# A change to a kernel

A Trainium2 kernel in raw Bass. Each change is traced through the code before it is run; then its result is given, and at the end why.

## The inputs

From the reference program:

~~~python
D_MODEL = 1024
BATCH = 1
SEQ = 256
DEPTH = 2
POOL_GROUPS = 4
POOL_GROUP_DIM = 128
POOL_WIDTH = POOL_GROUPS * POOL_GROUP_DIM
POOL_WINDOWS = (2, 4, 8, 16)
LRU_HEADS = 10
LRU_HEAD_DIM = 128
LRU_WIDTH = LRU_HEADS * LRU_HEAD_DIM
CONV_WIDTH = 4
LRU_C = 8.0
D_FF = 2816
EPS = 1e-6
IN_WIDTH = POOL_WIDTH + 2 * LRU_WIDTH + 2 * D_MODEL
GRID_W = 64
CTX_LEN = 256
N_MIXERS = 2
RMS_EPS = 1e-6
RW_HEAD = 64
RW_WIDTH = D_MODEL
RW_HEADS = RW_WIDTH // RW_HEAD
W_LORA = 64
A_LORA = 64
RW_IN_COLS = 4 * RW_WIDTH + 2 * (W_LORA + A_LORA)
RW_MIX_COLS = 3 * RW_WIDTH + 2 * (W_LORA + A_LORA)
GN_EPS = 64e-5
DA_HEADS = 8
DA_HEAD = 64
DA_VHEAD = 2 * DA_HEAD
DA_QW = DA_HEADS * 2 * DA_HEAD
DA_VW = DA_HEADS * DA_VHEAD
DA_GW = DA_VW
DA_IN_COLS = 2 * DA_QW + DA_VW + DA_GW
SUBLN_EPS = 1e-5
ROPE_THETA = 10000.0
ROPE_FREQS = DA_HEAD // 4
Q_BLOCK = 128
N_A = (DEPTH + 1) // 2
N_B = DEPTH // 2
_drawn_inputs = setup_inputs
def setup_inputs(seed=0):
    out = dict(first_inputs(seed))
    for name, value in second_inputs(seed + 1).items():
        if name != "x":
            out[name + "_2"] = value
    return out
def setup_inputs(seed=0):
    import zlib
    import numpy as np
    out = dict(_drawn_inputs(seed))
    spreads = {}
    factors = {'norm_ffn1': 4.375,
     'norm_mix': 3.768,
     'pool_b': 6.376,
     'conv_b': 3.109,
     'lru_b_a': 8.0,
     'lru_b_x': 8.0,
     'norm_ffn2': 5.512,
     'final_norm': 2.673,
     'norm_g_2': 6.323,
     'rw_w2_2': 64.0,
     'rw_a0_2': 6.805,
     'rw_a2_2': 7.511,
     'rw_ka_2': 2.861,
     'rw_gn_g_2': 64.0,
     'rw_gn_b_2': 64.0,
     'da_qn_2': 64.0,
     'da_kn_2': 64.0,
     'da_lam_2': 5.321,
     'da_subln_2': 64.0,
     'rw_kk_2': 8.0}
    for name, (base, spread) in spreads.items():
        noise = np.random.default_rng([zlib.crc32(name.encode()), seed]).standard_normal(out[name].shape)
        drawn = base * np.exp(spread * noise) if base else spread * noise
        out[name] = jnp.asarray(drawn.astype(out[name].dtype))
    for name, factor in factors.items():
        out[name] = (out[name] * factor).astype(out[name].dtype)
    return out
~~~

## The kernel

This version passes the check below. Parts that the changes do not touch are left out, as marked.

~~~python
import math
import numpy as np
import concourse.bass as bass
from concourse import mybir
F32 = mybir.dt.float32
ALU = mybir.AluOpType
ACT = mybir.ActivationFunctionType
AX_X = mybir.AxisListType.X
P = 128
D = 1024
DC = D // P
T = 256
# ... lines 13 to 24 left out
BANKS = 8
# ... lines 26 to 29 left out
def columns(*sizes):
    at, n = {}, 0
    for name, size in sizes:
        at[name] = n
# ... lines 34 to 37 left out
HEAD = 64
PAIRS = D // (2 * HEAD)
LORA = 64
T2 = 2 * T
GN_EPS = 64e-5
DECAY = math.exp(-0.5)
CHUNK = 64
STEPS = T2 // CHUNK
LEVELS = 6
GROUPS = STEPS // 2
# ... lines 48 to 57 left out
MOD_CHUNKS = 4
# ... lines 59 to 63 left out
def constants():
# ... lines 65 to 67 left out
    table = {
# ... lines 69 to 71 left out
        "earlier": np.tile(i[:, None] < i[None, :], (2, 1)),
        "writes_before": np.tile(np.concatenate([i[:, None] < i[None, :], i[:, None] <= i[None, :]], 1), (2, 1)),
# ... lines 74 to 92 left out
    table.update(rope_turn=np.kron(np.eye(2), turn), rope_cos=np.tile(np.cos(angle), (2, 1)),
                 rope_sin=np.tile(np.sin(angle), (2, 1)))
# ... lines 95 to 98 left out
    def __init__(self, after=None, turns=1, banks=range(BANKS)):
        self.after, self.turns, self.banks = after, turns, list(banks)
# ... lines 101 to 179 left out
def scan_side_tiles(q):
    pair, g = divmod(q, GROUPS)
# ... lines 182 to 237 left out
class Semaphores:
    def __init__(self, nc):
        new = nc.alloc_semaphore
# ... lines 241 to 271 left out
        self.mixed = new("mixed")
        self.lora_in = new("lora_in")
        self.kk_scaled = new("kk_scaled")
        self.kk_squared = new("kk_squared")
        self.wa_ready = new("wa_ready")
        self.kk_inverse = new("kk_inverse")
# ... lines 278 to 283 stand in the diff
        self.o_squared = new("o_squared")
        self.y_ready = new("y_ready")
        self.reversed_ready = new("reversed_ready")
        self.out_squared = new("out_squared")
        self.squared = new("squared")
# ... lines 289 to 295 left out
        self.gram_full = new("gram_full")
        self.stack_full = new("stack_full")
# ... lines 298 to 309 left out
class Arena:
    def __init__(self, whole, at=0):
        self.whole, self.at = whole, at
        self.size = whole.shape[1]
    def take(self, *shape):
        n = math.prod(shape)
        assert self.at + n <= self.size, (self.at, n, self.size)
        part = self.whole[:, self.at:self.at + n]
        self.at += n
        if len(shape) == 2:
            return part.rearrange("p (a b) -> p a b", a=shape[0])
        if len(shape) == 3:
            return part.rearrange("p (a b c) -> p a b c", a=shape[0], b=shape[1])
        if len(shape) == 4:
            return part.rearrange("p (a b c d) -> p a b c d", a=shape[0], b=shape[1], c=shape[2])
        return part
class Chain:
# ... lines 327 to 330 left out
    def __call__(self, ins):
        self.n += 1
        ins.then_inc(self.sem, 1)
# ... lines 334 to 336 left out
        self.nc, self.pe, self.ring, self.psum, self.s = nc, pe, ring, psum, s
# ... lines 338 to 375 left out
def build(nc, weights, ada_in, x_in, p1_in, lam_in, const_in, ctx_in, p2_in, c_in, lora_in, lam_vec_in, out):
    s = Semaphores(nc)
    psum = nc.alloc_psum_tensor("psum", [P, BANKS, 512], F32)
    ring = nc.alloc_sbuf_tensor("ring", [P, RING, SLOT_TILES * P], F32)
    arena = nc.alloc_sbuf_tensor("arena", [P, 42900], F32)
    keep = Arena(arena)
    const = keep.take(C_COLS)
    def c_view(name):
        return const[:, C_AT[name]:C_AT[name] + CONST[name].shape[1]]
# ... lines 385 to 396 left out
    s_state = keep.take(2, HEAD)
# ... lines 398 to 401 left out
    inv_count = c_view("inv_count").rearrange("p (g t) -> p g t", g=PG)
    first = Arena(arena, keep.at)
    x = first.take(DC, T)
    rms = first.take(T)
    rstd = first.take(T)
    xg = first.take(DC, T)
    sq = first.take(DC, T)
    second = Arena(arena, first.at)
    ta, tb, sa = first.take(2, T), first.take(2, T), first.take(2, T)
    u_pad = first.take(2, PAD + T)
    mixer = Arena(arena, first.at)
    hidden = first.take(FC, T)
# ... lines 414 to 421 left out
    scr = mixer.take(4, T)
    ada = mixer.take(2, DC, P)
    ada_c = mixer.take(DC, P)
    ada_sums = mixer.take(MOD_CHUNKS, 2, P)
    mod_flat = mod.rearrange("p l m c -> p (l m c)")
# ... lines 427 to 439 stand in the diff
    kk_buf, kk_sq = on_h.take(T2), on_h.take(T2)
    on_ring = Arena(ring.rearrange("p a b -> p (a b)"))
    ar = on_ring.take(2, 2, STEPS, 2 * CHUNK)
    bk = on_ring.take(2, 2, STEPS, 2 * CHUNK)
    v_rev = on_ring.take(2, CHUNK + T2)
    prod = on_ring.take(STEPS, CHUNK + 1), second.take(STEPS, CHUNK + 1)
    scan_at = second.at
    z_buf = second.take(1, P)
    on_counts = Arena(arena, C_AT["inv_count"])
    xi, t1 = on_counts.take(4, P), on_counts.take(4, P)
    ltm = second.take(4, P)
    yi = second.take(2, 4, P)
    shift_at = second.at
# ... lines 453 to 458 stand in the diff
    shift_pad = Arena(arena, shift_at).take(2, 2, T + 2)
    flat_v = rkv.rearrange("p a b -> p (a b)")
    k_all = rkv[:, 0:DC, :]
    v_tok = rkv[:, DC:2 * DC, :].rearrange("p h (c e) -> p h c e", c=4)
    q_all, g_all = (rkv[:, (4 + i) * 4:(5 + i) * 4, :].rearrange("p a b -> p (a b)").rearrange("p (h t) -> p h t", t=T)
# ... lines 464 to 466 left out
    attn = Arena(arena, x_at).take(DA_HEADS, T)
    on_scan = Arena(arena, scan_at)
    squares, norms, v_feat = on_scan.take(2, T2), on_scan.take(2, T2), on_scan.take(2, T2)
# ... lines 470 to 476 left out
    ps_t1, ps_x, ps_y = ([psum[:, 3 + jj, i * 2 * P:(i + 1) * 2 * P].rearrange("p (u t) -> p u t", u=2)
                          for jj in range(2)] for i in (0, 0, 1))
    def half(tile, jj):
        return tile[:, 2 * jj:2 * jj + 2, :].rearrange("p u (b t) -> p (u b) t", t=CHUNK)
    def inverse_step(q, level, jj):
        before = q * (2 * LEVELS - 1) + 1
# ... lines 483 to 485 left out
    with nc.Block() as block:
        @block.sync
        def _(sp):
            for dst, src in ((x, x_in), (const, const_in), (p1, p1_in), (lam, lam_in[:, 0:LAYERS * LH]),
                             (final_gain, lam_in[:, LAYERS * LH:]), (p2, p2_in), (c_vecs, c_in), (lam_vec[0:HEAD, :], lam_vec_in)):
                sp.dma_start(dst, src).then_inc(s.loaded, 16)
# ... lines 492 to 498 left out
            sp.dma_start(lora_w, lora_in).then_inc(s.context_loaded, 16)
# ... lines 500 to 503 left out
            sp.wait_ge(s.os_full, STEPS * PAIRS)
# ... lines 505 to 514 left out
        def _(pe):
# ... lines 516 to 518 left out
            def mean_square(order_name, base):
                out_ = st.bank(order_name)
# ... lines 521 to 524 left out
            with pe.Fori(0, LAYERS) as lay:
# ... lines 526 to 528 left out
                def modulation(i):
                    pe.wait_ge(s.mod_summed, (lay * 3 * DC + (i + 1) * MOD_CHUNKS) * 2)
                    out_ = st.bank(("mod", i), 2 * MOD_CHUNKS)
# ... lines 532 to 586 left out
            bank = st.bank(("rw", "mean_square"), T2)
# ... lines 588 to 591 left out
            for i, m in enumerate((4 * DC, 4 * DC + 1, *range(3 * DC), *range(3 * DC, 4 * DC))):
                st.product(("rw_in", m), [h2[:, kc, :] for kc in range(DC)], n=T2,
                           ready=(s.h_ready, 0) if i == 0 else None)
            assert st.k == SECOND_A_TILES
            st.finish(SECOND_A_SLOTS)
            st.start(SCAN)
            st.all_banks_empty(SCAN)
            same_head, identity = c_view("same_head"), c_view("identity")
# ... lines 600 to 606 stand in the diff
            ps_s = psum[:, 2, 0:P].rearrange("p (u t) -> p u t", u=2)
            def turned(q):
                pair, g = divmod(q, GROUPS)
                b = pair % 2
                out_ = st.bank(("bk_turned", q), 512)
                for u in range(4):
                    jj, d = divmod(u, 2)
                    mm = nc.tensor.transpose(out_[:, u * P:(u + 1) * P], bk[:, b, d, 2 * g + jj, :], identity)
                mm.then_inc(s.bank_full, 1)
                out_ = st.bank(("v_turned", q), 512)
                for u in range(4):
                    jj, d = divmod(u, 2)
                    at = (2 * g + jj) * CHUNK
                    if d == 0:
                        at += (2 * DC + pair) * T2 - CHUNK
                        src = flat_v[:, at:at + 2 * CHUNK]
                    else:
                        src = v_rev[:, b, at:at + 2 * CHUNK]
                    mm = nc.tensor.transpose(out_[:, u * P:(u + 1) * P], src, identity)
                mm.then_inc(s.bank_full, 1)
            def side(q):
                pair, g = divmod(q, GROUPS)
                for name in scan_side_tiles(q):
# ... lines 630 to 633 left out
                    out_ = st.bank(name, T2)
                    if kind == "kv":
                        pe.wait_ge(s.gram_taken, q + 1)
                        pe.wait_ge(s.act_taken, SCAN.taken(("v_turned", q)))
                        for u in range(4):
                            jj, d = divmod(u, 2)
                            for h in range(2):
                                mm = mm_(out_[halves[h], u * HEAD:(u + 1) * HEAD], gram_at(q % 2, jj, d, h)[HEAD:P, 0:CHUNK],
                                         uv[HEAD:P, q % 2, u, h * HEAD:(h + 1) * HEAD], start=True, stop=True)
                    elif kind == "kk_norm":
# ... lines 644 to 652 stand in the diff
                    elif kind == "o_var":
                        pe.wait_ge(s.o_squared, n + 1)
                        mm = mm_(out_, mean_of_head, kk_sq, start=True, stop=True)
                    elif kind == "bonus":
                        pe.wait_ge(s.bonus_in, n + 1)
                        mm = mm_(out_, same_head, tmp2, start=True, stop=True)
                    mm.then_inc(s.bank_full, 1)
            def scan_step(q, jj, stage):
                pair, g = divmod(q, GROUPS)
                b, par, step = pair % 2, q % 2, 2 * g + jj
                k = 2 * q + jj
                units = [(d, h) for d in range(2) for h in range(2)]
                if stage == "z":
# ... lines 666 to 668 left out
                    for d, h in units:
                        mm = mm_(ps_z[halves[h], d, :], ar[halves[h], b, d, step, 0:CHUNK], s_state[halves[h], d, :],
                                 start=True, stop=True)
                    mm.then_inc(s.z_full, 1)
                elif stage == "u":
                    pe.wait_ge(s.z_taken, k + 1)
                    for d, h in units:
                        mm = mm_(ps_u[h][:, d, :], yi[halves[h], par, 2 * jj + d, h * HEAD:(h + 1) * HEAD],
                                 z_buf[halves[h], 0, d * HEAD:(d + 1) * HEAD], start=True, stop=True)
                    mm.then_inc(s.u_full, 1)
                else:
                    pe.wait_ge(s.u_taken, k + 1)
                    for d, h in units:
                        cols = slice(h * HEAD, (h + 1) * HEAD)
                        o_ = ps_o[halves[h], d, :]
                        mm_(o_, s_state[halves[h], d, :], ar[halves[h], b, d, step, CHUNK:], start=True, stop=False)
                        mm_(o_, uv[:, par, 2 * jj + d, cols], gram_at(par, jj, d, h)[:, CHUNK:], start=False, stop=True)
                        mm = mm_(ps_s[halves[h], d, :], bk_t[:, par, 2 * jj + d, cols], uv[:, par, 2 * jj + d, cols],
# ... lines 687 to 693 stand in the diff
                pieces = [(jj, stage) for jj in range(2) for stage in ("z", "u", "os")] if q >= 1 else []
                def piece():
                    if pieces:
                        scan_step(q - 1, *pieces.pop(0))
                if q == PAIRS * GROUPS:
# ... lines 699 to 702 left out
                pair, g = divmod(q, GROUPS)
                b, par = pair % 2, q % 2
                if g == 0:
                    pe.wait_ge(s.pair_ready, 2 * pair + 2)
                    pe.wait_ge(s.reversed_ready, pair + 1)
# ... lines 708 to 725 stand in the diff
                        pe.wait_ge(s.xy_updated, inverse_step(q, level - 1, jj))
                        for u in (2 * jj, 2 * jj + 1):
                            mm = mm_(ps_t1[jj][:, u % 2, :], ltm[:, u, :], xi[:, u, :], start=True, stop=True)
                        mm.then_inc(s.t1_full, 1)
                    piece()
                    for jj in range(2):
                        pe.wait_ge(s.t1_masked, masked_step(q, level, jj))
                        for u in (2 * jj, 2 * jj + 1):
                            y_, t_ = yi[:, par, u, :], t1[:, u, :]
                            mm = mm_(ps_y[jj][:, u % 2, :], t_, y_, start=True, stop=True)
                            if level < LEVELS - 1:
                                mm = mm_(ps_x[jj][:, u % 2, :], y_, t_, start=True, stop=True)
# ... lines 738 to 740 left out
            for q in range(PAIRS * GROUPS + 1, (PAIRS + 1) * GROUPS):
# ... lines 742 to 745 left out
            for m in range(DC):
                st.product(("rw_out", m), [gate[:, kc, :] for kc in range(DC)], n=T2,
                           ready=(s.y_ready, 0) if m == 0 else None)
            bank = st.bank(("da", "mean_square"), T2)
            for kc in range(DC):
                pe.wait_ge(s.out_squared, kc + 1)
                mm = mm_(bank, mean_of_d, sq2[:, kc, :], start=(kc == 0), stop=(kc == DC - 1))
            mm.then_inc(s.bank_full, 1)
            for no, (kind, x_all, n) in enumerate((("k", k_all, T2), ("q", q_all, T))):
                for h in range(DA_HEADS + 2):
                    if h < DA_HEADS:
                        st.product((kind, h), [h2[:, kc, T2 - n:] for kc in range(DC)], n=n,
                                   ready=(s.h_ready, DC) if no == 0 and h == 0 else None)
                    if 1 <= h <= DA_HEADS:
                        pe.wait_ge(s.squared, no * DA_HEADS + h)
                        mm_(st.bank((kind + "_mean_square", h - 1), n), mean_of_head, squares[:, (h - 1) % 2, 0:n],
                            start=True, stop=True).then_inc(s.bank_full, 1)
                    if h >= 2:
                        pe.wait_ge(s.scaled, no * DA_HEADS + h - 1)
                        mm_(st.bank((kind + "_turned", h - 2)), c_view("rope_turn"), x_all[:, h - 2, n - T:],
                            start=True, stop=True).then_inc(s.bank_full, 1)
            for h in range(DA_HEADS + 1):
                if h < DA_HEADS:
                    st.product(("v", h), [h2[:, kc, :] for kc in range(DC)], n=T2)
                if h >= 1:
                    pe.wait_ge(s.act_taken, SECOND_B.taken(("v", h - 1)))
                    out_ = st.bank(("v_turned", h - 1), T2)
                    for c in range(4):
                        mm = nc.tensor.transpose(out_[:, c * P:(c + 1) * P], v_feat[:, (h - 1) % 2, c * P:(c + 1) * P],
# ... lines 775 to 782 left out
            for i in range(2 * DA_HEADS + 3):
                if i < 2 * DA_HEADS:
                    h, qb = divmod(i, 2)
                    for c in range(2):
                        mm_(st.bank(("scores", i, c), T2), q_all[halves[c], h, qb * P:(qb + 1) * P],
                            k_all[halves[c], h, :], start=True, stop=True).then_inc(s.bank_full, 1)
                if 1 <= i <= 2 * DA_HEADS:
                    pe.wait_ge(s.probs_ready, i)
                    out_ = st.bank(("probs_turned", i - 1), T2)
# ... lines 792 to 795 left out
                if i >= 2 and i % 2 == 0 and (i - 2) // 2 < DA_HEADS:
                    h = (i - 2) // 2
                    pe.wait_ge(s.dve_taken, SECOND_B.taken(("probs_turned", 2 * h + 1)))
                    out_ = st.bank(("o", h))
# ... lines 800 to 813 left out
        def _(act):
# ... lines 815 to 821 left out
            with act.Fori(0, LAYERS) as lay:
# ... lines 823 to 828 left out
                def root_mean_square(name, no):
                    act.wait_ge(s.bank_full, FIRST.full(name, lay))
                    nc.scalar.activation(rms, psum[:, FIRST.bank(name), 0:T], ACT.Sqrt,
# ... lines 832 to 848 left out
                for h in range(LH):
                    for name, dst, b in (("gate_a", t_half, "b_a"), ("gate_x", i_gate, "b_x")):
                        act.wait_ge(s.bank_full, FIRST.full((name, h), lay))
                        nc.scalar.activation(dst[:, h, :], psum[:, FIRST.bank((name, h)), 0:T], ACT.Sigmoid,
                                             bias=p1_col(lay, b, h)).then_inc(s.act_taken, 1)
                for h in range(LH):
                    act.wait_ge(s.act_taken, FIRST.taken(("gate_x", h), lay))
                    nc.scalar.activation(t_half[:, h, :], t_half[:, h, :], ACT.Tanh,
# ... lines 857 to 869 left out
            nc.scalar.activation(rms, psum[:, SECOND_A.bank(name), 0:T], ACT.Sqrt, bias=eps[:, 0:1]).then_inc(s.act_taken, 1)
# ... lines 871 to 876 left out
            nc.scalar.activation(norm_buf, psum[:, SECOND_A.bank(name), :], ACT.Sqrt, bias=eps[:, 0:1]).then_inc(s.act_taken, 1)
            for i, m in enumerate((4 * DC, 4 * DC + 1, *range(3 * DC))):
                act.wait_ge(s.bank_full, SECOND_A.full(("rw_in", m)))
                if i >= 2:
                    act.wait_ge(s.mixed, i - 1)
# ... lines 882 to 889 stand in the diff
                                     ACT.Silu).then_inc(s.act_taken, 1)
            def scan_tile(*name):
                act.wait_ge(s.bank_full, SCAN.full(name))
                return psum[:, SCAN.bank(name), :]
            def side_head(q):
                pair, g = divmod(q, GROUPS)
                n = pair + 1
                if g == 0 and n < PAIRS:
                    act.wait_ge(s.kk_scaled, n + 1)
                    nc.scalar.activation(kk_sq, kk_buf, ACT.Square).then_inc(s.kk_squared, 1)
                    if n == 0:
                        act.wait_ge(s.mixed, 3 * DC + 2)
                    nc.scalar.activation(v_rev[:, n % 2, CHUNK:].rearrange("p (s t) -> p s t", s=2),
                                         rkv[:, 2 * DC + n, :].rearrange("p (s t) -> p s t", s=2)[:, :, ::-1],
                                         ACT.Copy).then_inc(s.reversed_ready, 1)
                if g == 2 and pair >= 1:
                    act.wait_ge(s.dve_taken, SCAN.taken(("o_mean", pair - 1)))
                    nc.scalar.activation(kk_sq, rkv[:, DC + pair - 1, :], ACT.Square).then_inc(s.o_squared, 1)
            def side_tail(q):
                for *name, by in scan_side_tiles(q):
# ... lines 910 to 915 left out
                    elif kind == "kv":
                        nc.scalar.activation(kv_buf[q % 2], src[:, 0:4 * HEAD], ACT.Copy).then_inc(s.act_taken, 1)
# ... lines 918 to 921 left out
                    else:
# ... lines 923 to 926 left out
                        i, dst = (0, w_dir) if kind == "w" else (1, a_dir)
                        if kind == "w" and d == 0 and n >= 1:
                            act.wait_ge(s.bonus_in, n)
                        at = (2 * i + d) * DC + n
                        nc.scalar.activation(dst[:, d, :].rearrange("p (s t) -> p s t", s=2), src, ACT.Tanh,
                                             scale=0.5, bias=half_b[:, at:at + 1]).then_inc(s.act_taken, 1)
# ... lines 933 to 937 left out
            for q in range(-GROUPS, 0):
                side_head(q)
                side_tail(q)
            for q in range((PAIRS + 1) * GROUPS):
                pair, g = divmod(q, GROUPS)
                par = q % 2
                side_head(q)
                if q < PAIRS * GROUPS:
                    src = scan_tile("bk_turned", q)
                    nc.scalar.activation(bk_t[:, par, :, :], src.rearrange("p (u t) -> p u t", u=4),
                                         ACT.Copy).then_inc(s.act_taken, 1)
                    src = scan_tile("v_turned", q)
                    nc.scalar.activation(uv[CHUNK:P, par, :, :], src[CHUNK:P, :].rearrange("p (u t) -> p u t", u=4),
                                         ACT.Copy).then_inc(s.act_taken, 1)
                if 1 <= q <= PAIRS * GROUPS:
                    was_pair, was_g = divmod(q - 1, GROUPS)
                    for jj in range(2):
                        k = 2 * (q - 1) + jj
                        act.wait_ge(s.u_full, k + 1)
                        for h, (bank, at) in enumerate(U_BANKS):
                            ins = nc.scalar.activation(
                                uv[0:CHUNK, (q - 1) % 2, 2 * jj:2 * jj + 2, h * HEAD:(h + 1) * HEAD],
                                psum[0:CHUNK, bank, at:at + P].rearrange("p (u t) -> p u t", u=2), ACT.Copy, scale=-1.0)
                        ins.then_inc(s.u_taken, 1)
# ... lines 962 to 964 left out
                        at = (2 * was_g + jj) * CHUNK
                        nc.scalar.activation(o_dir[:, :, at:at + CHUNK],
                                             psum[:, 5, 128:256].rearrange("p (u t) -> p u t", u=2),
                                             ACT.Copy).then_inc(s.o_taken, 1)
# ... lines 969 to 976 left out
            for no, (kind, x_all, n) in enumerate((("k", k_all, T2), ("q", q_all, T))):
                for h in range(DA_HEADS + 1):
                    if h < DA_HEADS:
                        src = tile_b(kind, h, n=n)
                        nc.scalar.activation(squares[:, h % 2, 0:n], src, ACT.Square).then_inc(s.squared, 1)
                        nc.scalar.activation(x_all[:, h, :], src, ACT.Copy).then_inc(s.act_taken, 1)
# ... lines 983 to 988 left out
            for h in range(DA_HEADS + 1):
                if h < DA_HEADS:
                    nc.scalar.activation(v_feat[:, h % 2, :], tile_b("v", h), ACT.Copy).then_inc(s.act_taken, 1)
                if h >= 1:
                    nc.scalar.activation(v_tok[:, h - 1, :, :],
                                         tile_b("v_turned", h - 1).rearrange("p (c e) -> p c e", c=4),
                                         ACT.Copy).then_inc(s.act_taken, 1)
# ... lines 996 to 1014 left out
        def _(pool):
            tt, ts = nc.gpsimd.tensor_tensor, nc.gpsimd.tensor_scalar
# ... lines 1017 to 1019 left out
            def chunks(a, d):
                a = a.rearrange("p (s j t) -> p s j t", s=2, t=CHUNK)
# ... lines 1022 to 1024 left out
            def direction(n, d):
# ... lines 1026 to 1032 left out
                ar_, bk_ = ar[:, b, d, :, :], bk[:, b, d, :, :]
                link(ts(a_, a_, 0.5, 0.5, ALU.mult, ALU.add))
                tt(blocks(ar_[:, :, 0:CHUNK]), kk_, blocks(prod[d][:, :, 0:CHUNK]), ALU.mult)
                tt(blocks(ar_[:, :, CHUNK:]), r_, blocks(prod[d][:, :, 1:]), ALU.mult)
                link(tt(t4, kk_, a4, ALU.mult))
                link(tt(blocks(bk_[:, :, 0:CHUNK]), t4, w4, ALU.mult))
                link(ts(a_, a_, p2_col("ka", n), one_minus_ka[:, n:n + 1], ALU.mult, ALU.add))
                link(tt(t4, k_, a4, ALU.mult))
                tt(blocks(bk_[:, :, CHUNK:]), t4, w4, ALU.mult).then_inc(s.pair_ready, 1)
# ... lines 1042 to 1044 left out
            with pool.Fori(0, LAYERS) as lay:
                for m in range(3 * DC):
# ... lines 1047 to 1051 left out
                    i, k = divmod(m, MOD_CHUNKS)
                    if k == 0:
                        pool.wait_ge(s.dve_taken, FIRST.taken(("mod", (i - 1) % MOD_TILES), lay - 1 if i == 0 else lay))
                    for c in range(2):
                        step = ((lay * 3 * DC + m) * 2 + c) * 3
                        for n, (dst, a_, b_) in enumerate((
                                (ada_c, ada[:, m % 2, :, :], c_vecs[:, :, c].unsqueeze(2).to_broadcast([P, DC, P])),
                                (ada_c[:, 0:4, :], ada_c[:, 0:4, :], ada_c[:, 4:8, :]),
                                (ada_c[:, 0:2, :], ada_c[:, 0:2, :], ada_c[:, 2:4, :]))):
                            tt(dst, a_, b_, ALU.add if n else ALU.mult).then_inc(s.mod_product, 1)
                            pool.wait_ge(s.mod_product, step + n + 1)
                        tt(ada_sums[:, k, c, :], ada_c[:, 0, :], ada_c[:, 1, :], ALU.add).then_inc(s.mod_summed, 1)
# ... lines 1064 to 1073 stand in the diff
                    if behind:
                        pool.wait_ge(s.o_taken, STEPS * (was + 1))
                        tt(streams(rkv[:, DC + was, :]), streams(o_dir[:, 0, :]), streams(o_dir[:, 1, :])[:, :, ::-1],
                           ALU.add).then_inc(s.o_summed, 1)
                    if ahead:
# ... lines 1079 to 1083 left out
                if g == 3:
                    if behind:
# ... lines 1086 to 1088 left out
                        link(ts(o_, o_, p2_col("gn_g", was), p2_col("gn_b", was), ALU.mult, ALU.add))
                        link(tt(o_, o_, rkv[:, was, :], ALU.add))
                        tt(gate[:, was, :], o_, gate[:, was, :], ALU.mult).then_inc(s.y_ready, 1)
                    if ahead:
                        link(tt(streams(tmp), streams(a_dir[:, 0, :]), streams(a_dir[:, 1, :])[:, :, ::-1], ALU.add))
                        link(ts(tmp, tmp, p2_col("rk", n), None, ALU.mult))
# ... lines 1095 to 1099 left out
        def _(dve):
            tt, ts, stt = nc.vector.tensor_tensor, nc.vector.tensor_scalar, nc.vector.scalar_tensor_tensor
# ... lines 1102 to 1114 left out
            link(ts(lt[:, 2, :], lam, -1.0, None, ALU.mult))
# ... lines 1116 to 1118 left out
            link(ts(z, e, 2.0, None, ALU.add))
# ... lines 1120 to 1122 left out
            link(ts(acc, z2, 1.0 / 17, 1.0 / 15, ALU.mult, ALU.add))
# ... lines 1124 to 1131 left out
            with dve.Fori(0, LAYERS) as lay:
# ... lines 1133 to 1136 left out
                def take(ins, name, wait=True):
                    ins.then_inc(s.dve_taken, 1)
                    if wait:
                        dve.wait_ge(s.dve_taken, FIRST.taken(name, lay))
# ... lines 1141 to 1143 left out
                def modulation(i):
                    name, n = ("mod", i), 2 * MOD_CHUNKS
                    src = full(name)[:, 0:n].rearrange("p (m c) -> p m c", c=2)
                    dst = mod_flat[:, bass.ds(lay * 6 * DC + i * n, n)].rearrange("p (m c) -> p m c", c=2)
# ... lines 1148 to 1166 left out
                for h in range(LH):
# ... lines 1168 to 1172 left out
                    for k in range(1, CONV):
                        ins = stt(v[:, h, :], u[:, first_tap + k:first_tap + k + T],
# ... lines 1175 to 1177 left out
                    ins.then_inc(s.conv_written, 1)
                dve.wait_ge(s.conv_written, lay * LH + LH)
                for g in range(PG):
# ... lines 1181 to 1183 left out
                    for i in range(g + 1):
                        dst = (win_a, win_b)[i % 2]
# ... lines 1186 to 1229 left out
            def full2(order, name, n=T2):
                dve.wait_ge(s.bank_full, order.full(name))
                return psum[:, order.bank(name), 0:n]
            def take2(order, ins, name, wait=True):
                ins.then_inc(s.dve_taken, 1)
# ... lines 1235 to 1237 left out
            for layer in range(2):
                g_ = p2[:, P2["norm_g"] + layer * DC:P2["norm_g"] + (layer + 1) * DC]
                link(ts(gain[:, layer, :, :], mod[:, layer, DC:2 * DC, :], 1.0, None, ALU.add))
# ... lines 1241 to 1246 left out
            link(ts(one_minus_ka, ka, -1.0, 1.0, ALU.mult, ALU.add))
            link(ts(half_b, p2[:, P2["w0"]:P2["w0"] + 4 * DC], 0.5, None, ALU.mult))
            link(ts(mean_of_head, c_view("same_head"), 1.0 / HEAD, None, ALU.mult))
            def modulated_norm(layer, order, name):
                dve.wait_ge(s.act_taken, order.taken(name))
                link(nc.vector.reciprocal(norm_buf, norm_buf))
                for m in range(DC):
                    for c in range(2):
                        part = slice(c * T, (c + 1) * T)
                        link(stt(h2[:, m, part], xx[:, m, part], gain[:, layer, m, c:c + 1], norm_buf[:, part],
# ... lines 1257 to 1262 stand in the diff
                dve.wait_ge(s.act_taken, SECOND_A.taken(("rw_in", m)))
                u = shift_pad[:, i % 2, :, :]
                here = u[:, :, 1:T + 1]
                dst = (lora_lo[:, i, :] if i < 2 else rkv[:, m, :]).rearrange("p (s t) -> p s t", s=2)
# ... lines 1267 to 1269 left out
                stt(dst, t_, p2_col("mu", m - DC if m >= 4 * DC else m), here, ALU.mult, ALU.add).then_inc(s.mixed, 1)
                dve.wait_ge(s.mixed, i + 1)
# ... lines 1272 to 1274 left out
            link(nc.vector.memset(v_rev[:, :, 0:CHUNK], 0.0))
# ... lines 1276 to 1278 left out
            def inverse(a, by, pair):
                for i in range(4):
                    ins = nc.vector.reciprocal(a[:, i * P:(i + 1) * P], a[:, i * P:(i + 1) * P])
                    if i < 3:
                        yield
                ins.then_inc(by, 1)
            def side(q):
                pair, g = divmod(q, GROUPS)
                n, was = pair + 1, pair - 1
                if g == 1 and n < PAIRS:
                    dve.wait_ge(s.act_taken, SCAN.taken(("kk_norm", n)))
                    yield from inverse(norm_buf, s.kk_inverse, n)
                if g in (1, 2) and n < PAIRS:
# ... lines 1292 to 1294 left out
                    for j in range(STEPS):
                        part = w_[:, j * CHUNK:(j + 1) * CHUNK]
                        ins = nc.vector.tensor_tensor_scan(prod[d][:, j, 1:], part, part, 1.0, ALU.mult, ALU.bypass)
                        if j == STEPS - 1:
                            link(ins)
                        if j % 4 == 3:
                            yield
                    for j in range(0, STEPS, 2):
                        nc.vector.reciprocal(w_[:, j * CHUNK:(j + 2) * CHUNK].rearrange("p (j t) -> p j t", t=CHUNK),
                                             prod[d][:, j:j + 2, 1:])
                        yield
                    nc.vector.tensor_copy(p_end[:, n % 2, d, :], prod[d][:, :, CHUNK]).then_inc(s.products_ready, 1)
# ... lines 1307 to 1310 left out
            def take_side_tiles(q):
                pair, g = divmod(q, GROUPS)
                if g == 0 and 0 <= pair < PAIRS:
                    name = ("bonus", pair)
                    take2(SCAN, tt(rkv[:, pair, :], full2(SCAN, name), rkv[:, 2 * DC + pair, :], ALU.mult), name)
                if g == 2 and pair >= 1:
                    name = ("o_mean", pair - 1)
                    o_ = rkv[:, DC + pair - 1, :]
                    take2(SCAN, tt(o_, o_, full2(SCAN, name), ALU.subtract), name)
            for q in range(-GROUPS, 0):
                for _ in side(q):
                    pass
            bank0 = psum[:, 0, :].rearrange("p (i u t) -> p i u t", i=2, u=4)
            def mask(name):
                return c_view(name).unsqueeze(1).to_broadcast([P, 4, CONST[name].shape[1]])
            def take_z(k):
                dve.wait_ge(s.z_full, k + 1)
                q, jj = divmod(k, 2)
                if jj == 0:
                    dve.wait_ge(s.act_taken, SCAN.taken(("kv", q)))
                tt(z_buf[:, 0, :], psum[:, 5, 0:P], kv_buf[q % 2][:, jj * P:(jj + 1) * P], ALU.add).then_inc(s.z_taken, 1)
            def update_state(q, jj):
                pair, g = divmod(q, GROUPS)
# ... lines 1334 to 1338 left out
                link(tt(s_state, psum[:, 2, 0:P].rearrange("p (u t) -> p u t", u=2), s_state, ALU.add))
                tt(s_state, s_state, p_end[:, pair % 2, :, step:step + 1].to_broadcast([P, 2, HEAD]),
                   ALU.mult).then_inc(s.s_updated, 1)
            for q in range(PAIRS * GROUPS + 1):
                small = side(q)
                pair, g = divmod(q, GROUPS)
                par = q % 2
                take_side_tiles(q)
                if q == PAIRS * GROUPS:
# ... lines 1348 to 1353 left out
                dve.wait_ge(s.gram_full, q + 1)
                y_ = yi[:, par, :, :]
                for i, dst, name in ((0, xi, "minus_below0"), (1, y_, "minus_above0"), (1, ltm, "earlier")):
                    for h, rows in enumerate((slice(0, HEAD), slice(HEAD, P))):
                        ins = tt(dst[rows, :, h * HEAD:(h + 1) * HEAD], bank0[rows, i, :, :], mask(name)[rows, :, :],
                                 ALU.mult)
                link(ins)
# ... lines 1361 to 1369 stand in the diff
                        dve.wait_ge(s.t1_full, masked_step(q, level, jj))
                        tt(half(t1, jj), half(ps_t1[jj], 0), mask(f"below{level}"), ALU.mult).then_inc(s.t1_masked, 1)
                    if q >= 1:
                        if level in (1, 3):
                            take_z(2 * (q - 1) + (level == 3))
# ... lines 1375 to 1377 left out
                    for jj in range(2):
                        dve.wait_ge(s.xy_full, masked_step(q, level, jj))
                        y_part, x_part = y_[:, 2 * jj:2 * jj + 2, :], xi[:, 2 * jj:2 * jj + 2, :]
                        ins = tt(y_part, y_part, ps_y[jj], ALU.subtract)
                        if level < LEVELS - 1:
                            ins = tt(x_part, x_part, ps_x[jj], ALU.subtract)
                        ins.then_inc(s.xy_updated, 1)
# ... lines 1385 to 1389 left out
            for q in range(PAIRS * GROUPS + 1, (PAIRS + 1) * GROUPS):
# ... lines 1391 to 1393 left out
            def tile_b(*name, n=T2):
                return full2(SECOND_B, name, n)
            def take_b(ins, *name, wait=True):
                take2(SECOND_B, ins, name, wait)
            link(ts(subln, p2_col("subln", 0), 1.0 - LAM_INIT, None, ALU.mult))
            tt(lam_cols[0:HEAD, 0:2], lam_vec[0:HEAD, 0::2], lam_vec[0:HEAD, 1::2], ALU.mult).then_inc(s.lam_in, 1)
            for m in range(DC):
                src = tile_b("rw_out", m)
                for c in range(2):
                    part = slice(c * T, (c + 1) * T)
                    ins = stt(xx[:, m, part], src[:, part], mod[:, 0, 2 * DC + m, c:c + 1], xx[:, m, part],
                              ALU.mult, ALU.add)
                take_b(ins, "rw_out", m, wait=False)
            dve.wait_ge(s.dve_taken, SECOND_B.taken(("rw_out", DC - 1)))
            modulated_norm(1, SECOND_B, ("da", "mean_square"))
            rope_cos, rope_sin = c_view("rope_cos"), c_view("rope_sin")
            for no, (kind, x_all, n) in enumerate((("k", k_all, T2), ("q", q_all, T))):
# ... lines 1411 to 1427 left out
            for i in range(2 * DA_HEADS + 4):
                if i < 2 * DA_HEADS:
                    for c in range(2):
                        link(nc.vector.tensor_reduce(maxima[:, i % 2, c:c + 1], tile_b("scores", i, c), AX_X, ALU.max))
                    ts(maxima[:, i % 2, :], maxima[:, i % 2, :], -SCALE, None, ALU.mult).then_inc(s.max_ready, 1)
# ... lines 1433 to 1462 left out
def kernel(**inputs):
# ... lines 1464 to 1497 left out
    second = [rw_in[4 * DC:], rw_in[:3 * DC], rw_in[3 * DC:4 * DC]]
    second = np.concatenate([t_.reshape(-1, P, P) for t_ in second])
# ... lines 1500 to 1535 left out
~~~

## The check

Each version is built for the chip and then run in the instruction-level simulator with its race detector on. The run must end, and the outputs must be finite and agree with the reference within bounds. A version can fail by a data race, a semaphore race, a deadlock, NaN or inf, wrong values, a read of memory that it has not written, or a refusal by the build. The simulator fills memory that was never written with NaN and refuses most reads of bytes that still belong to an earlier tile.

## Change 1, to the kernel above

~~~diff
--- before.py
+++ after.py
@@ -278,6 +278,7 @@
         self.o_inverse = new("o_inverse")
         self.products_ready = new("products_ready")
         self.pool_chain = new("pool_chain")
+        self.spread_ready = new("spread_ready")
         self.pair_ready = new("pair_ready")
         self.bonus_in = new("bonus_in")
         self.o_summed = new("o_summed")
@@ -427,13 +428,13 @@
     xx = second.take(DC, T2)
     rkv = second.take(3 * DC, T2)
     gate = second.take(DC, T2)
-    lora_lo = second.take(2, T2)
+    lora_of = second.take(2, 2, T2)
     lora_w = second.take(2, PAIRS, P)
     x_at = keep.at
     h2 = Arena(arena, x_at + DC * T + 2 * T).take(DC, T2)
     sq2 = rkv[:, DC:2 * DC, :]
     on_x = Arena(arena, x_at)
-    gram = on_x.take(2, 2, 4, P)
+    gram = on_x.take(2, 4, 2, P)
     on_h = Arena(arena, x_at + DC * T + 2 * T)
     w_dir, a_dir = on_h.take(2, T2), on_h.take(2, T2)
     o_dir = on_h.take(2, T2)
@@ -453,6 +454,8 @@
     bk_t = second.take(2, 4, P)
     uv = second.take(2, 4, P)
     kv_buf = (second.take(4 * HEAD), on_ring.take(4 * HEAD))
+    lora_lo = Arena(arena, second.at).take(2, T2)
+    ar_spread = second.take(2, 4, 2 * P)
     norm_buf, o_norm = second.take(T2), second.take(T2)
     tmp = second.take(T2)
     tmp2 = Arena(arena, x_at + DC * T).take(T2)
@@ -600,7 +603,7 @@
             halves = (slice(0, HEAD), slice(HEAD, P))
             mm_ = nc.tensor.matmul
             gram_l, gram_lt = (psum[:, 0, i * 256:(i + 1) * 256].rearrange("p (u t) -> p u t", u=4) for i in (0, 1))
-            gram_stack = [psum[:, 1 + h, :].rearrange("p (u t) -> p u t", u=4) for h in (0, 1)]
+            gram_stack = psum[:, 1:3, :].rearrange("p b (u t) -> p (b u) t", u=2)
             ps_u = [psum[0:CHUNK, bank, at:at + P].rearrange("p (u t) -> p u t", u=2) for bank, at in U_BANKS]
             ps_z = psum[:, 5, 0:128].rearrange("p (u t) -> p u t", u=2)
             ps_o = psum[:, 5, 128:256].rearrange("p (u t) -> p u t", u=2)
@@ -644,9 +647,8 @@
                         pe.wait_ge(s.kk_squared, n + 1)
                         mm = mm_(out_, same_head, kk_sq, start=True, stop=True)
                     elif kind in ("w", "a"):
-                        d, rows = name[2], halves[name[2]]
                         i = 0 if kind == "w" else 1
-                        mm = mm_(out_, lora_w[rows, i, n, :], lora_lo[rows, i, :], start=True, stop=True)
+                        mm = mm_(out_, lora_w[:, i, n, :], lora_of[:, i, name[2], :], start=True, stop=True)
                     elif kind == "o_mean":
                         pe.wait_ge(s.o_summed, n + 1)
                         mm = mm_(out_, mean_of_head, rkv[:, DC + n, :], start=True, stop=True)
@@ -687,7 +689,7 @@
                                  start=True, stop=True)
                     mm.then_inc(s.os_full, 1)
             def gram_at(par, jj, d, h):
-                return gram[:, par, h, 2 * jj + d, :]
+                return gram[:, par, 2 * jj + d, h, :]
             for q in range(-GROUPS, 0):
                 side(q)
             for q in range(PAIRS * GROUPS + 1):
@@ -708,18 +710,19 @@
                 if q >= 1:
                     pe.wait_ge(s.gram_taken, q)
                     pe.wait_ge(s.s_updated, 2 * q - 1)
-                for first in (True, False):
-                    for u in range(4):
-                        jj, d = divmod(u, 2)
-                        for h in range(2):
-                            a_k, b_k = ar[halves[h], b, d, 2 * g + jj, :], bk[halves[h], b, d, 2 * g + jj, :]
-                            if first:
-                                mm_(gram_l[halves[h], u, :], a_k[:, 0:CHUNK], b_k[:, 0:CHUNK], start=True, stop=True)
-                                mm = mm_(gram_lt[halves[h], u, :], b_k[:, 0:CHUNK], a_k[:, 0:CHUNK], start=True,
-                                         stop=True)
-                            else:
-                                mm = mm_(gram_stack[h][:, u, :], b_k, a_k, start=True, stop=True)
-                    mm.then_inc(s.gram_full if first else s.stack_full, 1)
+                for u in range(4):
+                    jj, d = divmod(u, 2)
+                    for h in range(2):
+                        alpha = ar[halves[h], b, d, 2 * g + jj, 0:CHUNK]
+                        beta = bk[halves[h], b, d, 2 * g + jj, 0:CHUNK]
+                        mm_(gram_l[halves[h], u, :], alpha, beta, start=True, stop=True)
+                        mm = mm_(gram_lt[halves[h], u, :], beta, alpha, start=True, stop=True)
+                mm.then_inc(s.gram_full, 1)
+                pe.wait_ge(s.spread_ready, q + 1)
+                for u in range(4):
+                    jj, d = divmod(u, 2)
+                    mm = mm_(gram_stack[:, u, :], bk[:, b, d, 2 * g + jj, :], ar_spread[:, par, u, :], start=True, stop=True)
+                mm.then_inc(s.stack_full, 1)
                 turned(q)
                 for level in range(1, LEVELS):
                     for jj in range(2):
@@ -882,8 +885,11 @@
                 nc.scalar.activation(shift_pad[:, i % 2, :, 1:T + 1],
                                      psum[:, SECOND_A.bank(("rw_in", m)), :].rearrange("p (s t) -> p s t", s=2),
                                      ACT.Copy).then_inc(s.act_taken, 1)
-            act.wait_ge(s.mixed, 1)
-            nc.scalar.activation(lora_lo[:, 0, :], lora_lo[:, 0, :], ACT.Tanh).then_inc(s.lora_in, 1)
+            for i in range(2):
+                act.wait_ge(s.mixed, i + 1)
+                for d, rows in enumerate((slice(0, HEAD), slice(HEAD, P))):
+                    nc.scalar.activation(lora_of[rows, i, d, :], lora_lo[rows, i, :],
+                                         ACT.Copy if i else ACT.Tanh).then_inc(s.lora_in, 1)
             for m in range(3 * DC, 4 * DC):
                 act.wait_ge(s.bank_full, SECOND_A.full(("rw_in", m)))
                 nc.scalar.activation(gate[:, m - 3 * DC, :], psum[:, SECOND_A.bank(("rw_in", m)), :],
@@ -1064,10 +1070,22 @@
                         pool.wait_ge(s.mod_summed, (lay * 3 * DC + m) * 2 + c + 1)
             pool.wait_ge(s.slot_used, RING_AT_REST)
             pool.wait_ge(s.mixed, 3 * DC + 2)
+            pool.wait_ge(s.lora_in, 4)
+            link(nc.gpsimd.memset(ar_spread, 0.0))
+            def spread(q):
+                pair, g = divmod(q, GROUPS)
+                if q >= 2:
+                    pool.wait_ge(s.stack_full, q - 1)
+                for h, rows in enumerate((slice(0, HEAD), slice(HEAD, P))):
+                    dst = ar_spread[rows, q % 2, :, h * P:(h + 1) * P].rearrange("p (j d) t -> p d j t", d=2)
+                    ins = nc.gpsimd.tensor_copy(dst, ar[rows, pair % 2, :, 2 * g:2 * g + 2, :])
+                ins.then_inc(s.spread_ready, 1)
             for q in range(-GROUPS, (PAIRS + 1) * GROUPS):
                 pair, g = divmod(q, GROUPS)
                 n, was = pair + 1, pair - 1
                 ahead, behind = n < PAIRS, was >= 0
+                if -1 <= q < PAIRS * GROUPS - 1:
+                    spread(q + 1)
                 if g == 0 and ahead:
                     ts(kk_buf, rkv[:, DC + n, :], p2_col("kk", n), None, ALU.mult).then_inc(s.kk_scaled, 1)
                 if g == 1:
@@ -1257,6 +1275,7 @@
                                  ALU.mult, ALU.mult))
                         ins = ts(h2[:, m, part], h2[:, m, part], mod[:, layer, m, c:c + 1], None, ALU.add)
                     ins.then_inc(s.h_ready, 1)
+            link(nc.vector.memset(lora_of, 0.0))
             link(nc.vector.memset(shift_pad, 0.0))
             modulated_norm(0, SECOND_A, ("rw", "mean_square"))
             for i, m in enumerate((4 * DC, 4 * DC + 1, *range(3 * DC))):
@@ -1361,9 +1380,9 @@
                 tt(xi, xi, mask("identity"), ALU.add)
                 tt(y_, y_, mask("identity"), ALU.add).then_inc(s.xy_updated, 1)
                 dve.wait_ge(s.stack_full, q + 1)
-                for h in range(2):
-                    ins = tt(gram[:, par, h, :, :], psum[:, 1 + h, :].rearrange("p (u t) -> p u t", u=4),
-                             mask("writes_before"), ALU.mult)
+                for jj in range(2):
+                    ins = tt(gram[:, par, 2 * jj:2 * jj + 2, :, :].rearrange("p u h t -> p (u h) t"),
+                             psum[:, 1 + jj, :].rearrange("p (u t) -> p u t", u=4), mask("writes_before"), ALU.mult)
                 ins.then_inc(s.gram_taken, 1)
                 for level in range(1, LEVELS):
                     for jj in range(2):
~~~

### Trace

1. The hunks, in order.
- New semaphore `spread_ready`.
- `lora_lo` [2, T2] gives way to `lora_of` [2, 2, T2]; `gram` becomes [2, 4, 2, P].
- `lora_lo` now starts at `second.at`, the same address as the new `ar_spread` [2, 4, 2P].
- `gram_stack` views banks 1 and 2 as [P, 4, 256].
- The "w"/"a" matmul uses all 128 rows of `lora_w` and `lora_of[:, i, d, :]`.
- `gram_at` follows the new index order.
- PE gram loop split; the stack is four matmuls on `ar_spread` behind `spread_ready`.
- ACT fills `lora_of` in four activations, each incrementing `lora_in`.
- Pool waits `lora_in >= 4`, zeroes `ar_spread`, copies `ar` into it in `spread`.
- DVE zeroes `lora_of`.
- DVE takes `gram` per `jj` from bank `1 + jj`.

2. Space. `lora_of` adds 1024 floats and `ar_spread` 2048, so `second` grows by 3072 floats against 42900. `second` starts after `keep`, then `x`, `rms`, `rstd`, `xg`, `sq` = 2048 + 256 + 256 + 2048 + 2048 = 6656. Printed takes: `xx` 4096, `rkv` 12288, `gate` 4096, `lora_of` 2048, `lora_w` 2048, `prod` 520, `z_buf` 128, `ltm` 512, `yi` 1024, `bk_t` 1024, `uv` 1024, `kv_buf` 256, `ar_spread` 2048, `norm_buf` 512, `o_norm` 512, `tmp` 512 = 32648. With 6656 that is 39304, leaving 3596 for `keep`. `C_COLS` and the `keep` takes are left out, so the total cannot be formed; this stays a risk.

3. Does `shift_pad` overlap the new `lora_lo`? `shift_pad` takes 2·2·258 = 1032 floats from `shift_at`; `bk_t` + `uv` + `kv_buf[0]` cover 2304 before `lora_lo` begins. No overlap. `lora_lo` (1024) lies inside `ar_spread` (2048) and does not reach `norm_buf`.

4. `lora_lo` against `ar_spread`. DVE writes `lora_lo[:, i, :]` and increments `mixed`; ACT reads it after `act.wait_ge(s.mixed, i + 1)`. Each of the four reads increments `lora_in` on completion, and Pool waits `lora_in >= 4` before the memset. The overwrite comes after the last read, and PE no longer reads `lora_lo`.

5. `lora_of` zeroing. The DVE memset is linked, and precedes the `stt` that increments `mixed`, on which ACT waits before writing. ACT writes rows 0:64 of `d = 0` and rows 64:128 of `d = 1`; the rest stays zero. The full-row product then equals the former half product, as `lora_w` is loaded whole by `dma_start(lora_w, lora_in)`. `lora_of` starts at `first.at` + 20480; the memset stands beside the `shift_pad` memset, both after the first phase on DVE. The earlier owners of those bytes in `mixer` are partly left out.

6. Does PE wait for all four `lora_in` increments? No hunk changes a PE wait on `lora_in`; if there is one, it is left out. An old count of 1 would cover only `lora_of[0:64, 0, 0]`. A second chain exists: ACT issues `kk_sq` Square after the four activations and increments `kk_squared`; Pool now produces `kk_scaled` only after `lora_in >= 4`, ACT waits `kk_scaled`, and PE waits `kk_squared >= n + 1` at "kk_norm". So every PE instruction after "kk_norm" 0 is ordered behind all four writes. Whether "w" and "a" of pair 0 come after "kk_norm" 0 depends on `scan_side_tiles`, which is left out. DVE waits for "kk_norm" at `g == 1` ahead of the scan over `w_`, which suggests "kk_norm" comes first, without proving it.

7. `spread` timing on Pool. GROUPS = 8 / 2 = 4, PAIRS = 8. `spread(q + 1)` runs at the top of trip `q`, for q = -1 to 30. `spread(0)` runs at trip q = -1: `divmod(-1, 4)` = (-1, 3), so n = 0, g = 3, at the head of the body. It reads `ar[rows, 0, :, 0:2, :]`, both directions of pair 0. These are written by `direction(0, d)`. Are both calls made before the top of trip g = 3? The calls are left out (lines 1079 to 1083). DVE computes `prod[d]` at `g in (1, 2)`, which `direction` needs. The printed `g == 3` block reads `a_dir[:, 0]` and `a_dir[:, 1]` with `rk`, after `direction` has rewritten `a_` with `ka`; lines 1079 to 1083 have room for the `g == 2` branch. This places the calls at g = 1 and g = 2 or earlier than the `g == 3` block, but a call at g = 3 would have to stand before `if g == 3:`, inside the five hidden lines. The printed lines do not show a late call.

8. Same-engine order of `ar` writes and the copy. The two `tt` into `ar_` carry no increment, but the next `link(tt(t4, ...))` follows them and later links wait on `pool_chain`. The Trainium skill, GPSIMD Engine Reference, is read here as saying that each core serves its own 16 partitions in FIFO order and that a wait is needed only across cores; the copy reads and writes the same rows. Closed by the link after the writes.

9. Reuse of `ar_spread[:, par]`. `spread(q)` waits `stack_full >= q - 1`, meaning the stack of trip q - 2, the last reader of that parity, is complete. For q = 2: `stack_full >= 1`; q = 31: 30. PE waits `spread_ready >= q + 1`; counts 1 to 32 match 32 calls. The memset is linked before `spread(0)`.

10. Deadlock? Pool at trip q waits for PE's stack of trip q - 1. PE reaches it needing `spread_ready >= q`, given at Pool trip q - 1, `pair_ready` from earlier trips, and side tiles of trips up to q - 2, whose Pool inputs come at trips up to q - 2. DVE's `gram_taken` and `s_updated` for trip q - 1 depend on trip q - 2 and earlier work, plus `take_side_tiles(q - 2)`. No cycle appears.

11. Stack shapes. lhsT `bk[:, b, d, step, :]` is [128, 128], rhs [128, 256] block-diagonal by head, so columns h·128.. hold head h's gram. View `(b u)` with u = 2: index u = 2jj + d lands in bank 1 + jj, columns d·256. Two single-shot `start=True, stop=True` matmuls share a bank; the Trainium skill, PSUM, states that `first_mm` clears bits, not data. DVE reads bank 1 + jj as (d h) blocks into `gram[:, par, 2jj:2jj+2]` as "(u h)". `gram_at` matches. The copy's `dst` "p d j t" matches `ar`'s [d, step] order, three free dims, SBUF only on GpSimd.

12. Bank 2 is shared with `ps_s`. PE still waits `gram_taken >= q` and `s_updated >= 2q - 1` before the trip; DVE waits `stack_full` before reading both banks. The removed loop took no wait with it. All stack matmuls are now full-row.

13. Weighing. No printed line yields a certain fault. The open risks are the arena total, any hidden `lora_in` count, and the position of `direction`. The riskiest new access is PE's read of `lora_of`, closed through `pool.wait_ge(s.lora_in, 4)` and the `kk_scaled` to `kk_squared` chain. The forecast is a pass.

Verdict before the run: it passes the check (chance of passing: 62 in 100).

### Result

The version failed with a data race.

~~~text
RaceCondition: Serialization hazard (Pool instruction with Q7 core 0 reading SBUF partitions 64-79 then Pool instruction with Q7 core 4 reading SBUF partitions 64-79): the earlier instruction is Pool instruction #460 and engine Pool is only synchronized with Pool instructions through #458 when the current instruction issues; two Q7 cores both reading, or both writing, the same 16 SBUF partitions at the same time can corrupt data and hang the Pool engine (seen on trn2 hardware). Make the Pool engine wait for the earlier instruction's completion before it issues the current one.
Earlier instruction:
I-13098 :  PL TensorCopy out=[dt.float32@arena_set+2785021:[[42900, 64], [256, 2], [512, 2], [1, 128]]] in=[dt.float32@ring_set+655360:[[10240, 64], [1024, 2], [1, 256]]]  update:S[spread_ready]++1
Current instruction:
I-13099 :  PL TensorTensor out=[dt.float32@arena_set+42365:[[42900, 128], [1, 512]]] in=[dt.float32@arena_set+7157:[[42900, 128], [1, 512]], dt.float32@arena_set+7924:[[42900, 128], [256, 2], [-1, 256]]] op=AluOpType.add  update:S[pool_chain]++1
~~~

## Trying a fix

Earlier instruction #460, I-13098, is the `h = 1` copy of `spread(0)`: output offset 2785021 = 64 * 42900 + 39421, 64 rows starting at partition 64. Pool cores are counted from the operand's start, so core 0 reads 64-79. The current I-13099 is the 128-row add of `a_dir` into `tmp`; there core 4 reads 64-79. Only `spread_ready` is raised between them, and Pool never waits on it. Step 8 assumed fixed core ownership. The added loop over `rows` is the fault. With the offset copy kept, a repair must separate it from both neighbours: full-row work such as the `kk_scaled` product can also precede it unwaited. Linking the `h = 0` copy, whose cores match full-row work, covers the front; waiting on `spread_ready` covers the back. No other printed Pool operand starts off partition 0.

~~~diff
--- before.py
+++ after.py
@@ -1080,5 +1080,8 @@
                     dst = ar_spread[rows, q % 2, :, h * P:(h + 1) * P].rearrange("p (j d) t -> p d j t", d=2)
                     ins = nc.gpsimd.tensor_copy(dst, ar[rows, pair % 2, :, 2 * g:2 * g + 2, :])
+                    if h == 0:
+                        link(ins)
                 ins.then_inc(s.spread_ready, 1)
+                pool.wait_ge(s.spread_ready, q + 1)
             for q in range(-GROUPS, (PAIRS + 1) * GROUPS):
                 pair, g = divmod(q, GROUPS)
~~~

The link likely waits at once, so all earlier Pool work is complete before the `h = 1` copy issues, and the new wait completes that copy before any full-row instruction. Counts 1 to 32 match the calls, and Pool waits only on its own increments, so no cycle is added. The build accepted the space: `tmp` ends at 42365 + 512 = 42877. The remaining risk is a fault in later trips, in the stack layout or a hidden wait. Chance of passing: 80 in 100.

The patched version passed the check.

The run confirms that the two waits together remove the reported hazard and that no second fault shows; the patched version was not run on a chip. It cures the fault and keeps the block-diagonal stack. It gives up the overlap of the `h = 1` copy with the Pool work on either side. The link in front was not tested alone, and that it waits at once is a guess at the left-out body of `Chain`.

## Why change 1 failed

The rule comes from the message: two Q7 cores must not both read, or both write, the same 16 partitions at once. In a Pool compute instruction the cores are counted from the operand's start partition, so `rows = slice(HEAD, P)` moves the groups to other cores. The Trainium skill, GPSIMD Engine Reference, agrees that consecutive Pool instructions are no barrier between cores.

Before the change the printed Pool operands all started at partition 0. Each group then kept one core, so no two cores shared it.

The message reports corruption and hangs on trn2; no chip run is shown.

The trace in hindsight. Step 8 went wrong: "each core serves its own 16 partitions in FIFO order and that a wait is needed only across cores; the copy reads and writes the same rows." It took a fixed mapping to hold for an operand starting at partition 64, and the page does not say that a wait is needed only across cores. It also looked only at the Pool writes before the copy, never at the instruction after it.

The printed code showed both points. `ins.then_inc(s.spread_ready, 1)` was neither a `link` nor followed by a Pool wait, and at q = -1 the printed `g == 3` add over 128 partitions follows. Step 11 passed the operand as legal without noting its start partition, and step 13 ranked `lora_of` as the riskiest access instead.

Step 10 has a slip that did not matter: `spread_ready >= q` is reached by `spread(q - 1)`, which Pool calls at trip q - 2, not at trip q - 1. The count comes one trip earlier, so it adds no cycle.

Step 2 left the arena total as a risk. The message puts `tmp` at 42365, so it ends at 42877 of 42900 and the space fits. The patched version adds two waits on Pool and leaves the layout alone.

To carry over. When two GpSimd compute instructions touch the same partitions but their operands start at different partitions, different Q7 cores can serve the same 16 partitions. Where both read or both write them, check that Pool issues the later one only after a wait or an explicit drain that covers the earlier one's completion, and look both before and after an added instruction. An increment orders the Q7 cores only if Pool waits on it, directly or through another engine that waited on it.
